# A change to a kernel

A Trainium2 kernel in Tile. Each change is traced through the code before it is run; then its result is given, and at the end why.

## The inputs

From the reference program:

~~~python
D_MODEL = 1024
BATCH = 1
SEQ = 256
DEPTH = 1
ATT_Q_HEADS = 8
ATT_KV_HEADS = 2
ATT_HEAD_DIM = 64
WINDOW = 128
ATT_BLOCK = 128
GLA_HEADS = 4
GLA_DK = 64
GLA_DV = 128
GLA_GATE_RANK = 16
GLA_GATE_NORMALIZER = 16.0
GLA_CHUNK = 64
N_EXPERTS = 32
TOP_K = 4
D_EXPERT = 1024
SWIGLU_LIMIT = 7.0
SWIGLU_ALPHA = 1.702
MOE_BLOCK = 128
NORM_EPS = 1e-6
ATT_WIDTH = ATT_Q_HEADS * ATT_HEAD_DIM
ATT_KV_WIDTH = ATT_KV_HEADS * ATT_HEAD_DIM
GLA_K_WIDTH = GLA_HEADS * GLA_DK
GLA_V_WIDTH = GLA_HEADS * GLA_DV
MIX_WIDTH = ATT_WIDTH + GLA_V_WIDTH
IN_SPLITS = (ATT_WIDTH, ATT_KV_WIDTH, ATT_KV_WIDTH, GLA_K_WIDTH, GLA_K_WIDTH, GLA_V_WIDTH, GLA_V_WIDTH, GLA_GATE_RANK)
IN_WIDTH = 2 * ATT_WIDTH + 2 * ATT_KV_WIDTH + 2 * GLA_K_WIDTH + 2 * GLA_V_WIDTH + GLA_GATE_RANK - ATT_WIDTH
D_FF = 2816
A_HEADS = 8
A_HEAD_DIM = 64
A_WIDTH = A_HEADS * A_HEAD_DIM
MOBA_BLOCK = 256
MOBA_TOPK = 3
Q_CHUNK = 64
G_GROUPS = 8
G_CHUNK = 128
G_WIDTH = 512
G_GROUP_DIM = G_WIDTH // G_GROUPS
def setup_inputs(seed=0):
    out = dict(first_inputs(seed))
    for name, value in second_inputs(seed + 1).items():
        if name != "x":
            out[name + "_2"] = value
    return out
def setup_inputs(seed=0):
    import zlib
    import numpy as np
    out = dict(_drawn_inputs(seed))
    spreads = {}
    factors = {'g_post_mix': 4.626,
     'g_post_ffn': 8.0,
     'g_gla_norm': 2.715,
     'sinks': 4.359,
     'b_router': 3.606,
     'b_mlp1': 7.807,
     'b_mlp2': 8.0,
     'ffn1_norm_2': 2.792,
     'mix_norm_2': 2.812,
     'gmlp_ln_g_2': 8.0,
     'gmlp_ln_b_2': 45.82,
     'gmlp_b_s_2': 3.798,
     'b_gate_2': 8.0,
     'ffn2_norm_2': 3.149}
    for name, (base, spread) in spreads.items():
        noise = np.random.default_rng([zlib.crc32(name.encode()), seed]).standard_normal(out[name].shape)
        drawn = base * np.exp(spread * noise) if base else spread * noise
        out[name] = __import__('jax').numpy.asarray(drawn.astype(out[name].dtype))
    for name, factor in factors.items():
        out[name] = (out[name] * factor).astype(out[name].dtype)
    return out
~~~

## The kernel

This version passes the check below. Parts that the changes do not touch are left out, as marked.

~~~python
from contextlib import ExitStack
import numpy as np
import concourse.bass as bass
import concourse.tile as tile
from concourse import mybir
from concourse.bass import ds
from concourse._compat import with_exitstack
F32 = mybir.dt.float32
F32R = mybir.dt.float32r
BF16 = mybir.dt.bfloat16
I32 = mybir.dt.int32
U32 = mybir.dt.uint32
# ... lines 13 to 16 left out
T = 256
D = 1024
KD = D // 128
NE = 32
CAP = 64
MORE = 32
# ... lines 23 to 26 left out
GB = 2
NA = 4
N0 = 3
NB = 2
NC = 3
ND = 5
IN2 = (8, 0, 9, 1, 6, 2, 7, 3, 4, 5)
NORM_AT = 5
AHEAD = 2
@with_exitstack
def body(ctx: ExitStack, tc: tile.TileContext, I, out, dbg=None, n_experts=NE):
    nc = tc.nc
    dbg = dbg or {}
    def dump(name, ap):
        if name in dbg:
            nc.gpsimd.dma_start(dbg[name], ap)
    const = ctx.enter_context(tc.tile_pool(name="const", bufs=1))
    xpool = ctx.enter_context(tc.tile_pool(name="xres", bufs=1))
    ring = ctx.enter_context(tc.tile_pool(name="ring", bufs=1))
    rst = ctx.enter_context(ExitStack())
    mconst = rst.enter_context(tc.tile_pool(name="mconst", bufs=1))
    b13 = mconst.tile([128, 2 * D], BF16, name="b13")
    oh3 = mconst.tile([128, NE], BF16, name="oh3")
    b2 = mconst.tile([32, D], F32, name="b2")
    S1 = ctx.enter_context(ExitStack())
    Y = S1.enter_context(tc.tile_pool(name="proj", bufs=1))
    S2 = ctx.enter_context(ExitStack())
    E = S2.enter_context(tc.tile_pool(name="early", bufs=1))
# ... lines 55 to 66 stand in the diff
    slot_of = {}
    tiles = {}
    where = {}
    def add(key, *parts):
        where[key] = len(chunks)
        chunks.append(parts)
    def load_more():
        while state["loaded"] < len(chunks) and slots:
            i = state["loaded"]
            s = slots.pop(0)
            if i >= s[2]:
                continue
            t = s[0].tile([128, 2048], F32, name="chunk", tag=s[1], bufs=1)
            tiles[i] = t
            slot_of[i] = s
            for view, src in chunks[i]:
                nc.sync.dma_start(view(t), src)
            state["loaded"] += 1
    def raw(key):
        return tiles[where[key]]
    def done(key):
        slots.append(slot_of[where[key]])
        load_more()
    def more_slots(stack, name, n, limit, side="left"):
        pool = stack.enter_context(tc.tile_pool(name=name, bufs=1, side=side))
# ... lines 92 to 114 left out
    for j, n in ((2, 1), (4, 2), (3, 2), (5, 2), (6, 2), (7, 2), (8, 2), (None, 3)):
        if j is not None:
            add_in(j)
        for _ in range(n):
            add_ada(*mods.pop(0))
# ... lines 120 to 127 left out
    for e in range(n_experts):
        for k in range(KD):
            add(("m1", e, k), (flat(2048), I["w_mlp1"][0, e, k * 128:(k + 1) * 128, :]))
        for k in range(4):
            add(("m2", e, k), (cols(2, 1024), I["w_mlp2"][0, e, k * 256:(k + 1) * 256, :]
                               .rearrange("(f p) d -> p f d", p=128)))
    state["moe_end"] = len(chunks)
    def add_ffn(n):
        g, u, d = (I[f"ffn{n}_w_{s}_2"][0] for s in ("gate", "up", "down"))
# ... lines 137 to 158 left out
    slots.append((Y, "chunkp", state["in_end"]))
# ... lines 160 to 170 left out
    def bcast(name, n, src, pool=const):
        t = pool.tile([128, n], F32, name=name)
        nc.scalar.dma_start(t, bass.AP(tensor=src.tensor, offset=src.offset, ap=[[0, 128], [1, n]]))
        return t
    sink_b = bcast("sink_b", 8, I["sinks"])
    rout_b = bcast("rout_b", NE, I["b_router"])
# ... lines 177 to 185 left out
    w_rt = const.tile([128, KD, NE], F32, name="w_rt")
# ... lines 187 to 203 left out
    fold = const.tile([128, NE], F32, name="fold")
# ... lines 205 to 232 left out
    slot1 = iota("slot1", CAP, 1)
    iota_e = iota("iota_e", NE, 0)
    tokid = const.tile([128, 2], F32, name="tokid")
    nc.gpsimd.iota(tokid, pattern=[[128, 2]], base=0, channel_multiplier=1, allow_small_or_imprecise_dtypes=True)
    def transpose(dst, src):
        nc.tensor.transpose(dst, src, ident)
    def split(pool, src, shape, name, tag, bufs, hi_view=None):
        hi = pool.tile(shape, F32R, name=name + "h", tag=tag + "h", bufs=bufs)
        lo = pool.tile(shape, F32R, name=name + "l", tag=tag + "l", bufs=bufs)
        nc.scalar.activation(hi, src, AF.Copy)
        nc.vector.tensor_tensor(lo, src, hi.bitcast(F32), op=OP.subtract)
        return hi, lo
    def mm3(ps, wl, xl, nk, first=True, k0=0):
        (wh, wo), (xh, xo) = wl, xl
        for k in range(nk):
            for a, b in ((wh(k), xh[:, k0 + k, :]), (wh(k), xo[:, k0 + k, :]), (wo(k), xh[:, k0 + k, :])):
                nc.tensor.matmul(ps, a, b, start=first, stop=False, skip_group_check=True)
# ... lines 250 to 261 left out
    class Rstd:
# ... lines 263 to 265 left out
        def add(self, c, square):
            if self.p is None:
                self.p = self.ps("st")
            g = c % 4
            nc.tensor.matmul(self.p[32 * g:32 * g + 32, :T], avg[:, 0:32], square, start=(c < 4), stop=(c >= 4),
                             tile_position=(0, 32 * g), skip_group_check=True)
# ... lines 272 to 274 left out
        def tokens(self):
            pool = self.pool
            if self.part is None:
                self.part_out()
            q = self.ps("st2")
            for b in range(2):
                nc.tensor.matmul(q[:, b:b + 1], self.part[:, b * 128:(b + 1) * 128], over32[:, 0:1], start=(b == 0),
                                 stop=(b == 1), skip_group_check=True)
# ... lines 283 to 286 left out
        def rows(self):
            u = self.ps("st3")
            for b in range(2):
                nc.tensor.matmul(u[:, b * 128:(b + 1) * 128], self.y[:, b:b + 1].to_broadcast([128, 128]), ident,
                                 start=(b == 0), stop=(b == 1), skip_group_check=True)
            return u[:, :T]
    def down3(banks, w, xh, xl, first):
        wh, wl = w
        for c in range(KD):
            o = banks[c // 2][:, (c % 2) * 256:(c % 2) * 256 + 256]
            cs = slice(c * 128, (c + 1) * 128)
            f = first and c % 2 == 0
            for a, b in ((wh[:, cs], xh), (wh[:, cs], xl), (wl[:, cs], xh)):
                nc.tensor.matmul(o, a, b, start=f, stop=False, skip_group_check=True)
# ... lines 301 to 304 left out
    class Units:
        def __init__(self, pool, bufs, ahead, high=0):
            self.pool, self.bufs, self.ahead, self.high = pool, bufs, ahead, high
            self.items, self.got = [], {}
            self.highs = self.lows = 0
        def plan(self, key, view, last, spec=None):
            self.items.append((key, view, last, spec))
        def high_to(self, n):
            while self.highs < min(n, len(self.items)):
# ... lines 314 to 317 left out
                nc.scalar.activation(hi if spec is None else spec(hi), view(raw(key)), AF.Copy)
                self.got[self.highs] = hi
                self.highs += 1
        def emit_to(self, n):
            while self.lows < min(n, len(self.items)):
# ... lines 323 to 326 left out
                vh, vl = (hi, lo) if spec is None else (spec(hi), spec(lo))
                nc.vector.tensor_tensor(vl, view(raw(key)), vh.bitcast(F32), op=OP.subtract)
                self.got[self.lows] = (hi, lo)
                self.lows += 1
                if last:
                    done(key)
        def get(self, i):
            self.high_to(i + 1 + self.ahead + self.high)
            self.emit_to(i + 1 + self.ahead)
            return self.got.pop(i)
# ... lines 337 to 341 left out
    class Stats:
# ... lines 343 to 357 left out
        def rows_sb(self):
            rs = self.pool.tile([128, T], F32, name="rs", tag="rs", bufs=1)
            nc.scalar.activation(rs, self.r.rows(), AF.Copy)
            return rs
    class Normed:
# ... lines 363 to 367 left out
        def high(self, c0, c1):
            for c in range(c0, c1):
                nc.scalar.activation(self.hi[:, c, :], self.x[:, c, :], AF.Copy, scale=self.gain(c))
# ... lines 371 to 380 left out
    class Pipe:
        def __init__(self):
            self.steps = []
        def start(self, g):
            if next(g, self) is not self:
                self.steps.append(g)
        def tick(self):
            self.steps = [g for g in self.steps if next(g, self) is not self]
# ... lines 389 to 391 left out
    class Attention:
# ... lines 393 to 395 left out
        def step(self, i):
            pool, qT, kT = self.pool, self.qT, self.kT(i)
            ps = [self.bank("sc0"), self.bank("sc1")]
            for s in range(2):
                r = slice(64 * s, 64 * s + 64)
                nc.tensor.matmul(ps[s][:, 128:384], qT[r, i, 128:256], kT[r, :], start=True, stop=False,
                                 skip_group_check=True)
                nc.tensor.matmul(ps[s][:, 0:128], qT[r, i, 0:128], kT[r, 0:128], start=False, stop=False,
                                 skip_group_check=True)
# ... lines 405 to 433 left out
            for h in range(2):
                pt = wps("ptp")
# ... lines 436 to 440 left out
            for b in range(2):
                for s in range(2):
# ... lines 443 to 446 left out
                    else:
                        nc.tensor.matmul(o[:, 128:256], v, PT[:, s, 2, :], start=False, stop=True,
                                         skip_group_check=True)
# ... lines 450 to 463 left out
    with ExitStack() as ph:
        P = ph.enter_context(tc.tile_pool(name="pre", bufs=1, side="right"))
# ... lines 466 to 504 left out
        def modulated(i):
# ... lines 506 to 508 left out
            pt = wps("modt")
# ... lines 510 to 534 left out
        rs = st.rows()
# ... lines 536 to 560 left out
        Z = S0.enter_context(tc.tile_pool(name="att", bufs=1, side="right"))
# ... lines 562 to 572 left out
        def to_tok(src, dst):
            pt = bps("tt")
# ... lines 575 to 608 left out
        qs, ks, kd, qe = (Z.tile([128, 2, T], F32, name=n) for n in ("qs", "ks", "kd", "qe"))
# ... lines 610 to 617 left out
        def gla_gate():
            pg = bps("gap")
            for k in range(0, KD, 4):
                for j, h in enumerate((h1h, h1l)):
                    for g in range(4):
                        nc.tensor.matmul(pg[32 * g:32 * g + 32, :T], w_ga[:, k + g, :],
                                         h[:, k + g, :].bitcast(F32),
                                         start=(k + j == 0), stop=(k + j == 5), tile_position=(0, 32 * g),
                                         skip_group_check=True)
# ... lines 627 to 685 left out
        def gla_states():
            for n in range(3):
                pkv = bps("pkv")
                r = slice(64 * (n % 2), 64 * (n % 2) + 64)
                for j in range(2):
                    nc.tensor.matmul(pkv[:, j * 256:(j + 1) * 256], kdt[r, n // 2, j, :],
                                     gv[r, n // 2, j * 256:(j + 1) * 256], start=(j == 0), stop=False,
                                     skip_group_check=True)
# ... lines 694 to 704 left out
        def gla_out():
            for b in range(2):
                po = bps("po")
                for h in range(4):
                    nc.tensor.matmul(po[:, h * 128:(h + 1) * 128], AT[:, h, b, :], gv[:, b, h * 128:(h + 1) * 128],
                                     start=(h == 0), stop=False, skip_group_check=True)
                for j in range(2):
                    for c in range(2):
# ... lines 713 to 715 left out
                        nc.tensor.matmul(po[64 * c:64 * c + 64, j * 256:(j + 1) * 256], qe[:, j, n * 64:(n + 1) * 64],
                                         sts[:, n - 1, j, :], start=False, stop=False, skip_group_check=True)
                yield
                nc.scalar.activation(o_sb[:, b], po.rearrange("p (h v) -> p h v", h=4), AF.Copy)
# ... lines 720 to 730 left out
        def gla_end(h):
            pt = bps("ot")
            for b in range(2):
                transpose(pt[:, b * 128:(b + 1) * 128], o_sb[:, b, h, :])
            yield
            of = Z.tile([128, T], F32, name="of", tag="of", bufs=4)
            nc.vector.scalar_tensor_tensor(of, pt[:, :T], 0.5, sgT[:, h, :], op0=OP.mult, op1=OP.mult)
            nc.scalar.activation(mixh[:, 4 + h, :], of, AF.Copy)
# ... lines 739 to 764 left out
        def modulate_some(n):
            for _ in range(n):
                i, k = left.pop(0)
# ... lines 768 to 770 left out
        for u in range(18):
            ps = wps("proj")
# ... lines 773 to 776 left out
            if u < 4:
                nc.scalar.activation(qT[:, u, :], z, AF.Copy)
            elif u == 4:
                nc.scalar.activation(kT, z, AF.Copy)
            elif u == 5 or 10 <= u < 14:
                tmp = Y.tile([128, T], F32, name="vtmp", tag="vtmp", bufs=2)
                nc.scalar.activation(tmp, z, AF.Copy)
                pipe.start(later(to_tok(tmp, av if u == 5 else gv[:, :, (u - 10) * 128:(u - 9) * 128])))
            elif u < 8:
                nc.scalar.activation(gkT[:, u - 6, :], z, AF.Copy)
            elif u < 10:
                nc.scalar.activation(gqT[:, u - 8, :], z, AF.Copy, scale=0.125)
# ... lines 789 to 795 left out
        S1.close()
        S3 = ph.enter_context(ExitStack())
        Y = S3.enter_context(tc.tile_pool(name="wout", bufs=1, side="right"))
# ... lines 799 to 804 left out
        for k in range(8):
            if k == 4:
                pipe.drain()
                dump("mixT", mixh.bitcast(F32))
# ... lines 809 to 813 left out
        S3.close()
        S0.close()
    S4.close()
# ... lines 817 to 820 left out
    def plan_block():
        def reg(name):
            order[name] = len(U.items)
        def plan_ffn(n, seq):
            for f in range(NF):
                seq.append(("gu", f))
                if f:
                    seq.append(("d", f - 1))
            seq.append(("d", NF - 1))
# ... lines 830 to 855 left out
    def ffn(n, x, xn, seq, x_out, gain, each=None):
        with tc.tile_pool(name=f"ffn{n}", bufs=1, side="right") as F:
            return ffn_in(F, n, x, xn, seq, x_out, gain, each)
    def ffn_in(F, n, x, xn, seq, x_out, gain, each):
# ... lines 860 to 863 left out
        rs = None
        def act(f):
            gu = F.tile([128, 2, T], F32, name="gu", tag="gu", bufs=2)
            s = F.tile([128, T], F32, name="fs", tag="fs", bufs=2)
            nc.vector.tensor_tensor(gu, gups.pop(f).rearrange("p (a t) -> p a t", a=2),
                                    rs[:, None, :].to_broadcast([128, 2, T]), op=OP.mult)
# ... lines 870 to 873 left out
        for kind, f in seq:
            if kind == "gu":
                ps = gups[f] = wps("gu")
# ... lines 877 to 881 left out
                if f == 1:
                    rs = st.rows_sb()
# ... lines 884 to 889 left out
            else:
                if dps is None:
                    dps = [acc("dn") for _ in range(4)]
                down3(dps, U.get(order[("d", n, f)]), *sp.pop(f), f == 0)
        out = None
        if gain is not None:
            out = Normed(B, x_out, gain)
        for b in range(5):
            if b < 4:
# ... lines 899 to 901 left out
                if out is not None:
# ... lines 903 to 905 left out
            if b and out is not None:
                out.low(2 * b - 2, 2 * b)
        return out
    with ExitStack() as ph:
        P = ph.enter_context(tc.tile_pool(name="moe", bufs=1, side="right"))
        RS = ph.enter_context(ExitStack())
        R = RS.enter_context(tc.tile_pool(name="route", bufs=1, side="right"))
        more_slots(rst, "ringc", NC, state["moe_end"])
        hth = P.tile([128, 2, D], F32R, name="hth")
        htl = P.tile([128, 2, D], F32R, name="htl")
        q1 = P.tile([128, 2, NE], F32, name="q1")
        gt2 = P.tile([128, 2, NE, 2], F32, name="gt2")
        nit = P.tile([128, NE], I32, name="nit")
        def select(qsl, n, w=CAP, tag="sel", bufs=2):
            sel = P.tile([128, 2, n, w], F32R, name="sel", tag=tag, bufs=bufs)
            for b in range(2):
                nc.vector.tensor_tensor(sel[:, b, 0:n, :], slot1[:, None, 0:w].to_broadcast([128, n, w]),
                                        qsl(b).to_broadcast([128, n, w]), op=OP.is_equal)
            return sel
        def gather_rows(sel, w):
            xr = P.tile([128, D], F32, name="xr", tag="xr", bufs=1)
            for q in range(2):
                p = wps("xrp")
                f = True
                for b in range(2):
                    for h in (hth, htl):
                        nc.tensor.matmul(p[0:w, :], sel[:, b], h[:, b, q * 512:(q + 1) * 512], start=f, stop=False,
                                         skip_group_check=True)
                        f = False
                nc.scalar.activation(xr[0:w, q * 512:(q + 1) * 512], p[0:w, :], AF.Copy)
            return xr
        def gather_cols(xr, w, xg):
            for q in range(0, KD, 4):
                p = wps("xgp")
                for c in range(4):
                    nc.tensor.transpose(p[:, c * w:(c + 1) * w], xr[0:w, (q + c) * 128:(q + c + 1) * 128], ident[0:w, 0:w])
                nc.vector.tensor_tensor(xg[:, q:q + 4, 0:w], p[:, 0:4 * w].rearrange("p (c s) -> p c s", c=4),
                                        modT[:, 24 + q:28 + q][:, :, None].to_broadcast([128, 4, w]), op=OP.add)
        def group_size(gi):
            return min(GB, n_experts - gi * GB)
        def group_select(gi):
            e0 = gi * GB
            n = group_size(gi)
            return select(lambda b: q1[:, b, e0:e0 + n][:, :, None], n)
        def group_tile(gi):
            return P.tile([128, KD, group_size(gi) * CAP], F32, name="xg", tag="xg", bufs=2)
        ysq = R.tile([128, KD, T], F32, name="ysq")
        yg = R.tile([128, KD, T], F32, name="yg")
        st = Rstd(R, wps)
# ... lines 955 to 958 left out
        for c in range(KD):
            nc.scalar.activation(yg[:, c, :], y_ps[c // 2][:, (c % 2) * 256:(c % 2) * 256 + 256], AF.Copy,
                                 scale=gs[:, 1, c:c + 1])
        st.tokens()
        rs = st.rows()
        x1 = xpool.tile([128, KD, T], F32, name="x1", tag="xa")
        st = Rstd(R, wps)
        pl = wps("pl")
        for c in range(0, KD, 2):
            cs = slice(c, c + 2)
            nc.vector.tensor_tensor(yg[:, cs, :], yg[:, cs, :], rs[:, None, :].to_broadcast([128, 2, T]), op=OP.mult)
            nc.vector.tensor_tensor(x1[:, cs, :], yg[:, cs, :], xT[:, cs, :], op=OP.add)
            nc.scalar.activation(ysq[:, cs, :], x1[:, cs, :], AF.Square)
            for k in (c, c + 1):
                nc.scalar.activation(yg[:, k, :], x1[:, k, :], AF.Copy, scale=gs[:, 2, k:k + 1])
                st.add(k, ysq[:, k, :])
                g = k % 4
                nc.tensor.matmul(pl[32 * g:32 * g + 32, :T], w_rt[:, k, :], yg[:, k, :], start=(k < 4), stop=(k >= 4),
                                 tile_position=(0, 32 * g), skip_group_check=True)
        dump("x1T", x1)
        slots.append((xpool, "xb", state["moe_end"]))
        load_more()
        lpart = R.tile([128, T], F32, name="lpart")
        nc.scalar.activation(lpart, pl[:, :T], AF.Copy)
        yt = st.tokens()
        pl = wps("pl2")
        for b in range(2):
            nc.tensor.matmul(pl[:, b * 32:(b + 1) * 32], lpart[:, b * 128:(b + 1) * 128], fold, start=(b == 0),
                             stop=(b == 1), skip_group_check=True)
        rt = R.tile([128, 2, NE], F32, name="rt")
# ... lines 989 to 991 left out
        dump("logits", rt)
        pts = [acc("ht") for _ in range(4)]
        for q in range(2):
            for b in range(2):
                for c in range(4):
                    transpose(pts[2 * q + b][:, c * 128:(c + 1) * 128], yg[:, q * 4 + c, b * 128:(b + 1) * 128])
                nc.scalar.activation(hth[:, b, q * 512:(q + 1) * 512], pts[2 * q + b], AF.Copy, scale=yt[:, b:b + 1])
        v8 = R.tile([128, 2, 8], F32, name="v8")
        i8 = R.tile([128, 2, 8], U32, name="i8")
        if8 = R.tile([128, 2, 8], F32, name="if8")
# ... lines 1002 to 1006 left out
        oh = R.tile([128, 2, 4, NE], F32, name="oh")
        M = R.tile([128, 2, NE], F32, name="M")
        for b in range(2):
            nc.vector.tensor_tensor(oh[:, b], iota_e[:, None, :].to_broadcast([128, 4, NE]),
                                    if8[:, b, 0:4][:, :, None].to_broadcast([128, 4, NE]), op=OP.is_equal)
        for b in range(2):
            nc.vector.tensor_reduce(M[:, b, :], oh[:, b].rearrange("p k e -> p e k"), axis=AX.X, op=OP.add)
        pp = wps("pp")
        nc.tensor.matmul(pp[:, 0:32], strict, M[:, 0, :], start=True, stop=False, skip_group_check=True)
        nc.tensor.matmul(pp[:, 32:64], ones, M[:, 0, :], start=False, stop=False, skip_group_check=True)
        nc.tensor.matmul(pp[:, 32:64], strict, M[:, 1, :], start=False, stop=False, skip_group_check=True)
        nc.tensor.matmul(pp[:, 64:96], ones, M[:, 0, :], start=False, stop=False, skip_group_check=True)
        nc.tensor.matmul(pp[:, 64:96], ones, M[:, 1, :], start=False, stop=True, skip_group_check=True)
        ex = R.tile([128, 2, 4], F32, name="ex")
        es = R.tile([128, 2, 2], F32, name="esum")
        nc.vector.tensor_tensor(ex, v8[:, :, 0:4], v8[:, :, 0:1].to_broadcast([128, 2, 4]), op=OP.subtract)
        nc.scalar.activation(ex, ex, AF.Exp)
        nc.vector.scalar_tensor_tensor(q1, pp[:, 0:64].rearrange("p (b e) -> p b e", b=2), 1.0, M,
                                       op0=OP.add, op1=OP.mult)
        sel0 = group_select(0)
        for q in range(2):
            for b in range(2):
                sl = slice(q * 512, (q + 1) * 512)
                nc.vector.scalar_tensor_tensor(htl[:, b, sl], pts[2 * q + b], yt[:, b:b + 1],
                                               hth[:, b, sl].bitcast(F32), op0=OP.mult, op1=OP.subtract)
        xg0 = group_tile(0)
        gather_cols(gather_rows(sel0, group_size(0) * CAP), group_size(0) * CAP, xg0)
        cur = sel0, xg0
        og = R.tile([128, 2, 4, NE], F32, name="og")
        nc.vector.tensor_reduce(es[:, 0, :], ex, axis=AX.X, op=OP.add)
        nc.vector.reciprocal(es[:, 1, :], es[:, 0, :])
        nc.vector.tensor_tensor(ex, ex, es[:, 1, :][:, :, None].to_broadcast([128, 2, 4]), op=OP.mult)
        for b in range(2):
            nc.vector.tensor_tensor(og[:, b], oh[:, b], ex[:, b, :][:, :, None].to_broadcast([128, 4, NE]), op=OP.mult)
            nc.vector.tensor_reduce(gt2[:, b, :, 1], og[:, b].rearrange("p k e -> p e k"), axis=AX.X, op=OP.add)
            nc.vector.tensor_copy(gt2[:, b, :, 0], tokid[:, b:b + 1].to_broadcast([128, NE]))
        ni = R.tile([128, 2, NE], F32, name="ni")
        nc.vector.tensor_scalar(ni[:, 0, :], pp[:, 64:96], float(CAP) + 0.5, None, op0=OP.is_gt)
        for j in range(CAP + MORE, T, MORE):
# ... lines 1046 to 1061 stand in the diff
        def slots_of(e, sel, w, tg, sg):
            pm = wps("pm")
            for b in range(2):
                for c in range(128 // w):
                    nc.tensor.matmul(pm[w * c:w * c + w, 0:2], sel[:, b, :].bitcast(F32), gt2[:, b, e, :],
                                     start=(b == 0), stop=(b == 1), skip_group_check=True, tile_position=(0, w * c))
            nc.vector.tensor_copy(tg, pm[:, 0:2])
            nc.vector.tensor_scalar(sg, iota_t, pm[:, 0:1], None, op0=OP.is_equal)
        def blocks(us, w):
            n = 128 // w
            return [(us[i // n][w * (i % n):w * (i % n) + w, :], i, w * (i % n)) for i in range(4)]
        def up_start(us, w, e):
            for u, i, c in blocks(us, w):
                nc.tensor.matmul(u, oh3[:, e:e + 1].to_broadcast([128, w]), b13[:, i * 512:(i + 1) * 512], start=True,
                                 stop=False, skip_group_check=True, tile_position=(0, c))
        def up_k(us, w, wt, k, x):
# ... lines 1078 to 1085 stand in the diff
                l = P.tile([128, 256], F32, name="l", tag="l", bufs=2)
                nc.vector.tensor_scalar(g, uv[:, :, 0], 7.0, None, op0=OP.min)
                nc.scalar.activation(s, g, AF.Sigmoid, scale=1.702)
# ... lines 1089 to 1097 stand in the diff
        def down_q(yp, w, wt, q, aT, part=None):
            n = 128 // w
            m = D // n
            r, c = divmod(q, n)
            for h in range(2):
                a = aT[:, (2 * r + h) * 128 + c * w:(2 * r + h) * 128 + (c + 1) * w]
                for d in range(n):
                    o = h * D + d * m
                    if part is not None:
                        if o // 512 != part:
                            continue
                        o %= 512
                    nc.tensor.matmul(yp[w * d:w * d + w, 0:m], a, wt[:, o:o + m],
                                     start=(q + h == 0), stop=(q + h == 4), skip_group_check=True,
                                     tile_position=(0, w * d))
        def rows_out(yp, w, tg, tag="y"):
            m = w * D // 128
            yh = P.tile([128, m], F32R, name="yh", tag=tag + "h", bufs=1)
            yl = P.tile([128, m], F32R, name="yl", tag=tag + "l", bufs=1)
            nc.scalar.activation(yh, yp[:, 0:m], AF.Copy, scale=tg[:, 1:2])
            nc.vector.scalar_tensor_tensor(yl, yp[:, 0:m], tg[:, 1:2], yh.bitcast(F32), op0=OP.mult, op1=OP.subtract)
            return yh, yl
        def spread(rows, w, sg):
            for dd in range(w // 16):
                for dh in range(128 // w):
                    p = slice(w * dh, w * dh + w)
                    for y in rows:
                        nc.tensor.matmul(o_view(dh * (w // 16) + dd), y[p, dd * 128:(dd + 1) * 128], sg[p, :],
                                         start=False, stop=False, skip_group_check=True, tile_position=(w * dh, 0))
        NX = (T - CAP) // MORE
        tgx = P.tile([128, 2], F32, name="tgx")
        sgx = P.tile([128, T], F32R, name="sgx")
        ax = P.tile([128, 1, 256], F32, name="ax")
        aTx = P.tile([128, 256], F32, name="aTx")
        xgx = P.tile([128, KD, MORE], F32, name="xgx")
        def next_slots(e, done):
            nc.vector.tensor_scalar(q1[:, :, e:e + 1], q1[:, :, e:e + 1], -float(done), None, op0=OP.add)
            sel = select(lambda b: q1[:, b, e:e + 1][:, :, None], 1, MORE, "selx", 1)[:, :, 0]
            slots_of(e, sel, MORE, tgx, sgx)
            gather_cols(gather_rows(sel, MORE), MORE, xgx)
        def further(e):
            def load(key, n):
                wt = P.tile([128, 512], F32, name="wx", tag="wx", bufs=2)
                (view, src), = chunks[where[key]]
                if len(src.shape) == 2:
                    src = src[:, n * 512:(n + 1) * 512]
                else:
                    src = src[:, n // 2, (n % 2) * 512:(n % 2) * 512 + 512]
                nc.gpsimd.dma_start(wt, src)
                return wt
            next_slots(e, MORE)
            us = [wps("v")]
            up_start(us, MORE, e)
            for k in range(KD):
                for u, i, c in blocks(us, MORE):
# ... lines 1153 to 1232 stand in the diff
        plan_block()
        U.emit_to(1)
        spread(*late)
        st = Stats(B, wps)
        for q in range(4):
            st.square(2 * q, o_ps[q].rearrange("p (a t) -> p a t", a=2))
        st.add()
        E = ph.enter_context(tc.tile_pool(name="moe_end", bufs=1, side="right"))
        og = E.tile([128, KD, T], F32, name="og2")
        st.part_out()
        for c in range(KD):
            nc.scalar.activation(og[:, c, :], o_view(c), AF.Copy, scale=gs[:, 3, c:c + 1])
        st.tokens()
        U.emit_to(2)
        rs = st.rows()
        x2 = xpool.tile([128, KD, T], F32, name="x2", tag="xb")
        xn = Normed(B, x2, vcol("ffn1_norm_2"))
        for c in range(0, KD + 2, 2):
            if c < KD:
                cs = slice(c, c + 2)
                nc.vector.tensor_tensor(x2[:, cs, :], og[:, cs, :], rs[:, None, :].to_broadcast([128, 2, T]), op=OP.mult)
                nc.vector.tensor_tensor(x2[:, cs, :], x2[:, cs, :], x1[:, cs, :], op=OP.add)
                xn.high(c, c + 2)
            if c:
                xn.low(c - 2, c)
        dump("x2T", x2)
    x3 = xpool.tile([128, KD, T], F32, name="x3", tag="xa")
    xn = ffn(1, x2, xn, seq1, x3, vcol("mix_norm_2"))
    dump("x3T", x3)
    pipe = Pipe()
    with ExitStack() as mx:
        Q = mx.enter_context(tc.tile_pool(name="mix2", bufs=1, side="right"))
# ... lines 1265 to 1271 left out
        m2 = mx.enter_context(ExitStack())
        W = m2.enter_context(tc.tile_pool(name="mix2a", bufs=1, side="right"))
# ... lines 1274 to 1276 left out
        m3 = m2.enter_context(ExitStack())
        W3 = m3.enter_context(tc.tile_pool(name="mix2b", bufs=1, side="right"))
        lng = W3.tile([128, 512], F32, name="lng")
        lnb = W3.tile([128, 512], F32, name="lnb")
        for t, s in ((lng, I["gmlp_ln_g_2"]), (lnb, I["gmlp_ln_b_2"])):
            nc.gpsimd.dma_start(t, bass.AP(tensor=s.tensor, offset=s.offset, ap=[[0, 128], [1, 512]]))
# ... lines 1283 to 1287 left out
        def turned(src, dst, scale=None):
            for a in range(2):
                pt = acc("tt2")
                for b in range(2):
                    transpose(pt[:, b * 128:(b + 1) * 128], src[:, a, b * 128:(b + 1) * 128])
                d = dst[:, :, a * 128:(a + 1) * 128]
                yield
                if scale is None:
                    nc.scalar.activation(d, pt[:, :256].rearrange("p (b c) -> p b c", b=2), AF.Copy)
                else:
                    for b in range(2):
                        nc.scalar.activation(d[:, b, :], pt[:, b * 128:(b + 1) * 128], AF.Copy, scale=scale[:, b:b + 1])
        def gelu2(ps, rs, dst, j):
            z = W3.tile([128, 2, T], F32, name="z", tag="z", bufs=2)
            t = W3.tile([128, 2, T], F32, name="ge", tag="ge", bufs=2)
            nc.vector.tensor_tensor(z, ps, rs[:, None, :].to_broadcast([128, 2, T]), op=OP.mult)
# ... lines 1304 to 1308 left out
            d = ug[:, j:j + 2, :] if dst is None else W3.tile([128, 2, T], F32, name="vt2", tag="vt2", bufs=1)
            nc.vector.scalar_tensor_tensor(d, t, 1.0, z, op0=OP.add, op1=OP.mult)
            if dst is not None:
                yield
                yield from turned(d, dst)
        def values2(ps, dst):
            d = W3.tile([128, 2, T], F32, name="vt2", tag="vt2", bufs=1)
            nc.scalar.activation(d, ps, AF.Copy)
            yield
            yield from turned(d, dst, st.r.y)
        def spatial_weights(ws, wT):
            for q in range(2):
                pt = acc("wst")
                for g in range(4):
                    transpose(pt[:, g * 128:(g + 1) * 128], ws[:, q * 4 + g, :])
                nc.scalar.activation(wT[:, q * 4:q * 4 + 4, :], pt.rearrange("p (g i) -> p g i", g=4), AF.Copy)
# ... lines 1325 to 1343 left out
        def spatial(i):
            pm = acc("mx")
            for s in range(2):
                nc.tensor.matmul(pm[64 * s:64 * s + 64, :T], ident[0:32, 2 * i + s:2 * i + s + 1].to_broadcast([32, 64]),
                                 bs[:, None, :].to_broadcast([32, 2, 128]), start=True, stop=False,
                                 skip_group_check=True)
            for b in range(2):
                for s in range(2):
                    g = 2 * i + s
                    nc.tensor.matmul(pm[64 * s:64 * s + 64, b * 128:(b + 1) * 128], vg[:, b, g * 64:(g + 1) * 64],
                                     wT[:, g, :], start=False, stop=False, skip_group_check=True)
# ... lines 1355 to 1357 left out
            nc.scalar.activation(gmh[:, i, :], t, AF.Copy)
# ... lines 1359 to 1361 left out
        rs = None
        held = []
        for n, j in enumerate(IN2):
            ps = wps("z2")
            for a in range(2):
# ... lines 1367 to 1376 left out
                elif 2 * n + a == 2:
                    rs = st.rows_sb()
# ... lines 1379 to 1381 left out
            held.append((j, ps.rearrange("p (a t) -> p a t", a=2)))
            while rs is not None and held:
                k, z = held.pop(0)
                i = 2 * (k % 2)
                if k < 2:
                    nc.scalar.activation(q2[:, i:i + 2, :], z, AF.Copy)
                elif k < 4:
                    nc.vector.tensor_tensor(k2[:, i:i + 2, :], z, rs[:, None, :].to_broadcast([128, 2, T]), op=OP.mult)
                elif k < 6:
                    pipe.start(values2(z, v2[:, :, i * 128:(i + 2) * 128]))
                else:
                    pipe.start(gelu2(z, rs, None if k < 8 else vg[:, :, i * 128:(i + 2) * 128], i))
# ... lines 1394 to 1399 left out
        for j in range(8):
            ps = wps("gt")
# ... lines 1402 to 1410 left out
            nc.vector.tensor_tensor(g, ps.rearrange("p (a t) -> p a t", a=2), rs[:, None, :].to_broadcast([128, 2, T]),
# ... lines 1412 to 1415 left out
        dump("gm2", gmh.bitcast(F32))
        dump("att2", ath.bitcast(F32))
        m3.close()
        m2.close()
        W = mx.enter_context(tc.tile_pool(name="mix2d", bufs=1, side="right"))
        mgh = W.tile([128, KD, T], F32R, name="mgh")
        mgl = W.tile([128, KD, T], F32R, name="mgl")
        def merged(c, ps):
# ... lines 1424 to 1427 left out
            nc.scalar.activation(mgh[:, c, :], g[:, 0, :], AF.Copy)
            yield
            nc.vector.tensor_tensor(mgl[:, c, :], g[:, 0, :], mgh[:, c, :].bitcast(F32), op=OP.subtract)
        for j in range(2):
            for a in range(2):
                ua, ug = (U.get(order[(s, j, a)]) for s in ("ba", "bg"))
                for o in range(2):
                    ps = wps("br")
# ... lines 1436 to 1442 left out
        for j in range(4):
            for a in range(2):
                c = 2 * j + a
                ps = wps("o2")
# ... lines 1447 to 1452 left out
        dump("x4T", x4)
# ... lines 1454 to 1456 left out
    st = Stats(B, wps)
    fin = B.tile([128, KD, T], F32, name="fin", tag="nhi", bufs=1)
    def last(b):
        for c in (2 * b, 2 * b + 1):
            nc.scalar.activation(fin[:, c, :], x5[:, c, :], AF.Copy, scale=fg(c))
        st.square(2 * b, x5[:, 2 * b:2 * b + 2, :])
    ffn(2, x4, xn, seq2, x5, None, last)
    dump("x5T", x5)
    for q in range(2):
        for c in range(4 * q, 4 * q + 4):
            for b in range(2):
                if c == 4 * q:
                    pts.append(acc("fin"))
# ... lines 1470 to 1474 left out
    for b in range(2):
        for q in range(2):
            sl = slice(q * 512, (q + 1) * 512)
            if q:
                nc.scalar.activation(o_tok[:, b, sl], pts[2 * q + b], AF.Copy, scale=y[:, b:b + 1])
# ... lines 1480 to 1503 left out
~~~

## The check

Each version is built for the chip and then run in the instruction-level simulator with its race detector on. The run must end, and the outputs must be finite and agree with the reference within bounds. A version can fail by a data race, a semaphore race, a deadlock, NaN or inf, wrong values, a read of memory that it has not written, or a refusal by the build. The simulator fills memory that was never written with NaN and refuses most reads of bytes that still belong to an earlier tile. Tile gives a tile its slot at its first write; tiles of one tag take their slots in the order in which the code first writes them, while other ready work may be reordered; a deadlock over slots is found when the kernel is built. The race detector takes semaphore waits and drains, with what follows from them, as order. Queue order serves between TensorE's matmuls and transposes, except in the row-tile case below; on another engine it does not order a compute instruction's write after an earlier compute instruction's read, whatever the distance. It also counts as data races, when nothing orders them, two engines on one PSUM bank and 32-partition quadrant, reads included; two matmuls from different row tiles of one tiling mode into one bank and quadrant; and two Pool instructions in which different Q7 cores both read or both write the same 16 partitions, the cores being counted from each operand's start partition. A wait on an engine's compute instruction covers its earlier compute instructions. Most reads of SBUF or PSUM bytes last written under another tensor's name are refused, padding included.

## Change 1, to the kernel above

~~~diff
--- before.py
+++ after.py
@@ -55,12 +55,17 @@
     S4 = ctx.enter_context(ExitStack())
     FC = S4.enter_context(tc.tile_pool(name="first", bufs=1, side="right"))
     psA = ctx.enter_context(tc.tile_pool(name="psA", bufs=4, space=bass.MemoryType.PSUM))
-    psW = ctx.enter_context(tc.tile_pool(name="psW", bufs=4, space=bass.MemoryType.PSUM))
+    SW = ctx.enter_context(ExitStack())
+    banks = {"w": SW.enter_context(tc.tile_pool(name="psW", bufs=4, space=bass.MemoryType.PSUM))}
     ctx.enter_context(tc.manual_schedule())
     def acc(name):
         return psA.tile([128, 512], F32, name=name, tag="acc")
     def wps(name):
-        return psW.tile([128, 512], F32, name=name, tag="w")
+        if len(banks) == 1:
+            return banks["w"].tile([128, 512], F32, name=name, tag="w")
+        tags = banks["tags"]
+        tags.append(tags.pop(0))
+        return banks["w"].tile([128, 512], F32, name=name, tag=tags[-1], bufs=1)
     chunks = []
     state = {"loaded": 0}
     slots = [(ring, f"chunk{i}", 10 ** 9) for i in range(NA)]
@@ -1046,16 +1051,15 @@
             nc.vector.tensor_scalar(ni[:, 1, :], pp[:, 64:96], float(j) + 0.5, None, op0=OP.is_gt)
             nc.vector.tensor_tensor(ni[:, 0, :], ni[:, 0, :], ni[:, 1, :], op=OP.add)
         nc.vector.tensor_copy(nit, ni[:, 0, :])
-        gd = R.tile([128, 2, NE], F32, name="gd")
+        gd = P.tile([128, 2, NE], F32, name="gd")
         gT = P.tile([32, T], F32, name="gT")
         nc.vector.tensor_copy(gd, gt2[:, :, :, 1])
-        pt = wps("gtp")
-        for b in range(2):
-            transpose(pt[0:32, b * 128:(b + 1) * 128], gd[:, b, :])
-        nc.scalar.activation(gT, pt[0:32, :T], AF.Copy)
-        dump("gT", gT)
         RS.close()
         more_slots(rst, "ringd", ND, state["moe_end"])
+        SW.close()
+        MW = ph.enter_context(ExitStack())
+        banks["w"] = MW.enter_context(tc.tile_pool(name="psM", bufs=1, space=bass.MemoryType.PSUM))
+        banks["tags"] = ["w0", "w1"]
         o_ps = [acc("moe_o") for _ in range(4)]
         def o_view(c):
             return o_ps[c // 2][:, (c % 2) * 256:(c % 2) * 256 + 256]
@@ -1078,8 +1082,9 @@
             for u, i, c in blocks(us, w):
                 nc.tensor.matmul(u, x, wt[:, i * 512:(i + 1) * 512], start=False, stop=(k == KD - 1),
                                  skip_group_check=True, tile_position=(0, c))
-        def glu(us, a_sb):
-            for r, u in enumerate(us):
+        def glu(us, a_sb, rs=(0,)):
+            for r in rs:
+                u = us[r]
                 uv = u.rearrange("p (f s) -> p f s", s=2)
                 g = P.tile([128, 256], F32, name="g", tag="g", bufs=2)
                 s = P.tile([128, 256], F32, name="s", tag="s", bufs=2)
@@ -1089,9 +1094,8 @@
                 nc.vector.tensor_scalar(l, uv[:, :, 1], -7.0, 7.0, op0=OP.max, op1=OP.min)
                 nc.vector.tensor_tensor(g, g, s, op=OP.mult)
                 nc.vector.scalar_tensor_tensor(a_sb[:, r, :], l, 1.0, g, op0=OP.add, op1=OP.mult)
-        def turn(a_sb, w, aT):
-            pt = wps("apt")
-            for r in range(w // 32):
+        def turn(a_sb, rs, aT, pt):
+            for r in rs:
                 for h in range(2):
                     transpose(pt[:, (2 * r + h) * 128:(2 * r + h + 1) * 128], a_sb[:, r, h * 128:(h + 1) * 128])
                 nc.scalar.activation(aT[:, r * 256:(r + 1) * 256], pt[:, r * 256:(r + 1) * 256], AF.Copy)
@@ -1153,80 +1157,96 @@
                     nc.tensor.matmul(u, xgx[:, k, :], load(("m1", e, k), i), start=False, stop=(k == KD - 1),
                                      skip_group_check=True, tile_position=(0, c))
             glu(us, ax)
-            turn(ax, MORE, aTx)
+            turn(ax, (0,), aTx, wps("apt"))
             yp = wps("yp")
             for q in range(4):
                 for n in range(4):
                     down_q(yp, MORE, load(("m2", e, q), n), q, aTx, n)
             spread(rows_out(yp, MORE, tgx, "yx"), MORE, sgx)
-        def slot_tiles(e, sel, j):
-            tg = P.tile([128, 2], F32, name="tg", tag="tg", bufs=2)
-            sg = P.tile([128, T], F32R, name="sg", tag="sg", bufs=2)
-            slots_of(e, sel[:, :, j], CAP, tg, sg)
-            return tg, sg
         ng = -(-n_experts // GB)
         ahead = late = None
-        nxt = slot_tiles(0, cur[0], 0)
         for e in range(n_experts):
             gi, j = divmod(e, GB)
-            tg, sg = nxt
-            aT = P.tile([128, 512], F32, name="aT", tag="aT", bufs=2)
+            look = j == 0 and gi + 1 < ng
+            sel, xg = cur
             more = nc.values_load(nit[0:1, e:e + 1], min_val=0, max_val=NX)
+            if look:
+                nsel = group_select(gi + 1)
+            us = [banks["w"].tile([128, 512], F32, name=f"u{i}", tag=f"u{i}") for i in range(2)]
+            def up(i, ks, us=us, xg=xg, e=e, j=j):
+                for k in ks:
+                    for u, n, c in blocks(us, CAP)[2 * i:2 * i + 2]:
+                        nc.tensor.matmul(u, xg[:, k, j * CAP:(j + 1) * CAP], raw(("m1", e, k))[:, n * 512:(n + 1) * 512],
+                                         start=False, stop=(k == KD - 1), skip_group_check=True, tile_position=(0, c))
+            up_start(us, CAP, e)
+            for k in range(3):
+                up(0, (k,))
+                up(1, (k,))
+            if late is not None:
+                spread(*late)
+            else:
+                pt = wps("gtp")
+                for b in range(2):
+                    transpose(pt[0:32, b * 128:(b + 1) * 128], gd[:, b, :])
+                nc.scalar.activation(gT, pt[0:32, :T], AF.Copy)
+                dump("gT", gT)
+                for c in range(KD):
+                    nc.tensor.matmul(o_view(c), b2[:, c * 128:(c + 1) * 128], gT, start=(c % 2 == 0), stop=False,
+                                     skip_group_check=True)
+            if look:
+                w = group_size(gi + 1) * CAP
+                xr = gather_rows(nsel, w)
+            for k in range(3, 5):
+                up(0, (k,))
+                up(1, (k,))
+            if look:
+                nxg = group_tile(gi + 1)
+                gather_cols(xr, w, nxg)
+                ahead = nsel, nxg
+            up(0, range(5, KD))
+            up(1, range(5, KD))
             with tc.If(more > 0):
                 next_slots(e, CAP)
+                vs = [wps("v")]
+                up_start(vs, MORE, e)
+                for k in range(KD):
+                    up_k(vs, MORE, raw(("m1", e, k)), k, xgx[:, k, :])
+                glu(vs, ax)
+            for k in range(KD):
+                done(("m1", e, k))
             a_sb = P.tile([128, 2, 256], F32, name="a_sb", tag="a_sb", bufs=1)
-            vs = [wps("v")]
-            us = [wps("u0"), wps("u1")]
-            up_start(us, CAP, e)
-            for h in range(2):
-                ks = range(4 * h, 4 * h + 4)
-                for k in ks:
-                    up_k(us, CAP, raw(("m1", e, k)), k, cur[1][:, k, j * CAP:(j + 1) * CAP])
-                with tc.If(more > 0):
-                    if h == 0:
-                        up_start(vs, MORE, e)
-                    for k in ks:
-                        up_k(vs, MORE, raw(("m1", e, k)), k, xgx[:, k, :])
-                    if h:
-                        glu(vs, ax)
-                if h:
-                    glu(us, a_sb)
-                for k in ks:
-                    done(("m1", e, k))
-                if h == 0:
-                    if late is not None:
-                        spread(*late)
-                    else:
-                        for c in range(KD):
-                            nc.tensor.matmul(o_view(c), b2[:, c * 128:(c + 1) * 128], gT, start=(c % 2 == 0), stop=False,
-                                             skip_group_check=True)
-            if j == 0 and gi + 1 < ng:
-                nsel = group_select(gi + 1)
-                xr = gather_rows(nsel, group_size(gi + 1) * CAP)
-            if e + 1 < n_experts:
-                nxt = slot_tiles(e + 1, (cur if j < GB - 1 else ahead)[0], (e + 1) % GB)
-            turn(a_sb, CAP, aT)
+            aT = P.tile([128, 512], F32, name="aT", tag="aT", bufs=1)
+            tg = P.tile([128, 2], F32, name="tg", tag="tg", bufs=1)
+            sg = P.tile([128, T], F32R, name="sg", tag="sg", bufs=1)
+            glu(us, a_sb)
+            pt = wps("apt")
+            turn(a_sb, (0,), aT, pt)
+            slots_of(e, sel[:, :, j], CAP, tg, sg)
+            glu(us, a_sb, (1,))
             yp = wps("yp")
-            for q in range(4):
+            down_q(yp, CAP, raw(("m2", e, 0)), 0, aT)
+            turn(a_sb, (1,), aT, pt)
+            for q in range(1, 4):
                 down_q(yp, CAP, raw(("m2", e, q)), q, aT)
-            late = rows_out(yp, CAP, tg), CAP, sg
-            if j == 0 and gi + 1 < ng:
-                xg = group_tile(gi + 1)
-                gather_cols(xr, group_size(gi + 1) * CAP, xg)
-                ahead = nsel, xg
-            if j == GB - 1:
-                cur = ahead
+            tags, banks["tags"] = banks["tags"], ["u0", "u1"]
             with tc.If(more > 0):
-                turn(ax, MORE, aTx)
-                yp = wps("yp")
+                turn(ax, (0,), aTx, wps("apt"))
+                yx = wps("yp")
                 for q in range(4):
-                    down_q(yp, MORE, raw(("m2", e, q)), q, aTx)
-                spread(rows_out(yp, MORE, tgx, "yx"), MORE, sgx)
+                    down_q(yx, MORE, raw(("m2", e, q)), q, aTx)
+                spread(rows_out(yx, MORE, tgx, "yx"), MORE, sgx)
                 with tc.If(more > 1):
                     with tc.For_i(1, more, 1):
                         further(e)
+            banks["tags"] = tags
             for q in range(4):
                 done(("m2", e, q))
+            late = rows_out(yp, CAP, tg), CAP, sg
+            if j == GB - 1:
+                cur = ahead
+        MW.close()
+        del banks["tags"]
+        banks["w"] = ctx.enter_context(tc.tile_pool(name="psV", bufs=4, space=bass.MemoryType.PSUM))
         rst.close()
         B = ctx.enter_context(tc.tile_pool(name="blk2", bufs=1))
         U = Units(B, 5, AHEAD, 1)
~~~

### Trace

1. The hunks in diff order.
   - Pools: `psW` moves under its own stack `SW`. `wps` keeps the old path while `banks` has one entry; otherwise it rotates `banks["tags"]`, one bank per tag.
   - `gd` moves from `R` to `P`. The `gtp` transposes leave this place. `SW` closes, and `psM` opens with tags `w0`, `w1`, later `u0`, `u1`.
   - `glu` takes a list `rs`. `turn` takes `rs` and a PSUM tile `pt`.
   - `further` calls `turn(ax, (0,), aTx, wps("apt"))`. `slot_tiles` goes away.
   - The expert loop is reordered: `u0`, `u1` accumulate the up product; the gather for the next group comes between; `apt`, `pm`, `yp` follow; the `If` uses tags `u0`, `u1`; `rows_out` comes last.
   - After the loop `MW` closes and `psV` opens with four banks.

2. PSUM count. Is there room? `psA` has 4 tiles of [128, 512] F32, which is 2048 bytes, one bank each. `psM` has four tags with bufs=1, so 4 banks. The sum is 8 banks, and the Trainium skill's PSUM page gives 8 per partition. `psW` is closed before `psM` opens, and `psM` before `psV`. This fits.

3. `gd`. Who writes it before the first read? `nc.vector.tensor_copy(gd, gt2[:, :, :, 1])` still comes before `RS.close()`, and the tile now belongs to `P`, so the transposes in expert 0 read live bytes. It costs 2·32·4 = 256 bytes. `gT` is then written in the `else` branch at e=0, ahead of the `b2` matmuls that read it. Those matmuls hold `start=(c % 2 == 0)` on each o bank and precede every `spread`, because the first `late` is consumed at e=1, and the spreads inside e=0's `If` come later in that trip. Closed.

4. Up product. `up_start` puts start=True on `us[0][0:64]`, `us[0][64:128]` and the same halves of `us[1]`. These are separate quadrants, so one start does not clear the other's bits. `up(0, ...)` takes blocks 0 and 1, `up(1, ...)` blocks 2 and 3. The k ranges are 0..2, 3..4, 5..7, so all eight run, and stop falls at k=7. The column position is 0 or 64 with row 0 throughout, so no two row tiles meet in a bank.

5. Chunk slots. All eight `m1` chunks are now held until after the first `If`. Can `raw(("m1", e, 7))` be missing? The printed constants give NA=4, NC=3 and ND=5 plus the `xb` slot, 13 without counting others. Eight `m1` and four `m2` make 12. The `done` calls then free `m1` in order. The exact bodies of `more_slots` are left out, but the printed counts show no shortage.

6. SBUF buffers now at bufs=1. `sg` of expert e−1 is read by `spread(*late)` before `slots_of` of expert e writes the next one. `yh`, `yl` are read by the same spread before the next `rows_out`. `tg` is read by `rows_out` at the end of its own trip. `aT` and `a_sb` are consumed before the next trip writes them. `sel` and `xg` have bufs=2: at j=0 the current and the next group are live, and two slots serve.

7. Rotation of the work banks, early part. With `["w0", "w1"]` the first `wps` gives `w0`, the next `w1`. At e=0: gtp `w0`; xrp `w1`, `w0`; xgp `w1`, `w0`. Each of these is fully read by its copy before its tag returns. Inside the first `If`: pm `w1`, xrp `w0`, `w1`, xgp `w0`, `w1`, v `w0`. `v` is read by `glu(vs, ax)` before any later call. No tile is outlived by a successor up to here.

8. Rotation, late part, e=0. The calls are `pt = wps("apt")`, giving `w1`; inside `slots_of`, `pm = wps("pm")`, giving `w0`; then `yp = wps("yp")`, giving `w1` again. So `apt` and `yp` share one tag of one slot. Is `pt` finished when `yp` is first written? The code reads:
   `down_q(yp, CAP, raw(("m2", e, 0)), 0, aT)`
   `turn(a_sb, (1,), aT, pt)`
   The first line is `yp`'s first write. The second transposes into `pt[:, 256:384]` and `pt[:, 384:512]` and copies them out on ScalarE. So `pt` has accesses left after the first write of its successor in the slot.

9. Does the parity ever separate them? Between `apt` and `yp` lies exactly one `wps` call, in every trip, with two tags in rotation. For a trip with j=1 (e=1: no gather, `If` six calls, then apt, pm, yp) the pair again coincides. At e=31 likewise. The clash does not depend on the number of earlier calls.

10. Following it. `yp` takes the slot only when `pt` is released, and the release depends on all of `pt`'s accessors, among them the transposes and the ACTIVATE of `turn(a_sb, (1,), aT, pt)`. Those transposes come after `down_q` in TensorE's code order, under `ctx.enter_context(tc.manual_schedule())`. In that order TensorE waits at q=0's first matmul for ScalarE's last copy from `pt`, and that copy waits for transposes queued behind that matmul. TensorE's reorder window, by the Trainium skill's TensorE page, pulls only LDWEIGHTS ahead and keeps MATMULs in program order, so the chip would not break the circle. Could the builder move the transposes ahead? They need `glu(us, a_sb, (1,))` and nothing from `yp`, so a free scheduler could, but the manual schedule stands against it. Its body is not printed, which leaves some doubt.

11. The other reused banks. In the second `If`, `["u0", "u1"]` serve `apt` as `u0` and `yx` as `u1`. `us` has been read by both `glu` calls by then, and `turn(ax, (0,), ...)` ends before `yx` is written. In `further` the eight calls pm, xrp, xrp, xgp, xgp, v, apt, yp each drain before their tag returns. `yp` on `w1` survives the `If` untouched. No collision arises here, as accesses to one tile's bank by two engines are serialized.

12. Operands. `down_q` at q=0 has r=0, c=0 and reads `aT` columns 0:64 and 128:192, which `turn(a_sb, (0,), ...)` has written. q=1 also has r=0; q=2 and 3 read columns 256:512, written by the second `turn`. Data would be right if the slots allowed the order.

13. Weighing. Space, flags, producers and chunk order close. The single fault is the slot shared by `apt` and `yp` in step 8, met in expert 0 on every trip through the code in written order. The forecast is a slot deadlock, found at build; the remaining chance lies in the scheduler hoisting the second `turn`.

Verdict before the run: it deadlocks (chance of passing: 12 in 100).

### Result

The version deadlocked.

~~~text
DeadlockException: Deadlock detected!
Tile yp_2269 (needed by I-2270, InstMatmult from kernel.py::1114) is waiting for a slot of tag 'w1' of pool 'psM' (bufs=1); all of that tag's slots are held by apt_2250.
If the tiles on a line above must be live at the same time, raise bufs= for their tag or give some of them another tag.
  line 1520, in kernel: with tile.TileContext(nc) as tc:
~~~

## Trying a fix

Step 8 found this: the message's `yp_2269`, waiting at tag 'w1' of 'psM' (bufs=1), held by `apt_2250`, is that pair. A repair must make the calls of `apt` and `yp` adjacent; drawing `pm` first gives `yp` the finished `pm`'s bank and keeps the early `down_q`.

~~~diff
--- before.py
+++ after.py
@@ -1220,7 +1220,7 @@
             sg = P.tile([128, T], F32R, name="sg", tag="sg", bufs=1)
             glu(us, a_sb)
+            slots_of(e, sel[:, :, j], CAP, tg, sg)
             pt = wps("apt")
             turn(a_sb, (0,), aT, pt)
-            slots_of(e, sel[:, :, j], CAP, tg, sg)
             glu(us, a_sb, (1,))
             yp = wps("yp")
~~~

In expert 0 without counting the `If` differently, `pm` takes `w1`, `apt` `w0`, `yp` `w1`. `pm` is finished by the writes of `tg` and `sg`, which need nothing from `yp`, so no circle remains. Three calls stay three, and later parity is unchanged; banks and SBUF do not grow. The old `sg` was read by `spread(*late)`. The main risk is a second fault, such as a race or another deadlock, hidden behind the first. Chance of passing: 79 in 100.

The patched version passed the check.

The run confirms that drawing `pm` first lets the version pass; the patched version was not run on a chip. The patch cures the fault and keeps the early `down_q`; it gives up only `slots_of` standing after the first `turn`. "must make the calls of `apt` and `yp` adjacent" is too strong: finishing the second `turn` before `yp` is first written would also free the slot. No other printed place needs mending.

## Why change 1 failed

A tile takes its slot at its first write, and an earlier tile of a one-slot tag gives the slot up only after its last access. The first is a rule of the check; the message shows the second, as `apt_2250` still holds the slot that `yp_2269` needs. Before the change, `turn` finished its whole tile before the down product began, and the pool `psW` had four slots under one tag, so no down product waited for a slot on transposes that stand behind it in the code.

On a chip. The build stops while the instructions are being ordered, so no program exists and nothing reaches a chip.

The trace in hindsight. Steps 8 to 10 decided it, with the right cause, and these deciding steps hold.

Step 10 left open whether the builder could hoist the second `turn` above `down_q`; the failing build settles that it did not. That step rested on the manual schedule, whose body is not printed. Step 5 rested partly on the left-out body of `more_slots`; the passing run of the patched version shows that the chunk slots suffice.

To carry over. When tiles share the slots of a tag, write the tag of each call in code order and check that no tile has an access that must wait, by its engine's order or through data, for the first write of the later tile that needs its slot, especially where one helper's work is split around another's.
